# A change to a kernel

A Trainium2 kernel in Tile. Each change is traced through the code before it is run; then its result is given, and at the end why.

## The inputs

From the reference program:

~~~python
D_MODEL = 2048
BATCH = 1
SEQ = 256
DEPTH = 1
A_HEADS = 4
A_DK = 256
A_DV = 512
B_HEADS = 16
B_DK = 128
B_DV = 128
CONV_K = 5
CHUNK = 64
N_BRANCH = 2
D_FF = -(-8 * D_MODEL // (3 * 256)) * 256
EPS = 1e-6
ADA_SCALE = 0.5
A_QK = A_HEADS * A_DK
A_V = A_HEADS * A_DV
B_QKV = 2 * B_HEADS * B_DK + B_HEADS * B_DV
B_V = B_HEADS * B_DV
IN_SIZES = (
    A_QK,
    A_QK,
    A_V,
    A_V,
    2 * A_HEADS,
    2 * A_HEADS,
    B_QKV,
    B_V,
    2 * B_HEADS,
    2 * B_HEADS,
    N_BRANCH * D_MODEL,
)
IN_SPLITS = tuple(int(s) for s in np.cumsum(IN_SIZES)[:-1])
D_IN = int(sum(IN_SIZES))
kernel_name = 'hybrid_mlstm_gdn_bidir_block'
_drawn_inputs = setup_inputs
def setup_inputs(seed: int = 0) -> dict:
    key = jax.random.key(seed)
    ks = jax.random.split(key, 24)
    f32 = jnp.float32
    nrm = lambda k, shape, s: jax.random.normal(k, shape, f32) * s
    gain = lambda k, shape: 1.0 + 0.02 * jax.random.normal(k, shape, f32)
    dt = jnp.exp(jax.random.uniform(ks[10], (DEPTH, 2, B_HEADS), f32, np.log(1e-3), np.log(1e-1)))
    return {
        'x': nrm(ks[0], (BATCH, SEQ, D_MODEL), 1.0),
        'c': nrm(ks[1], (BATCH, D_MODEL), 1.0),
        'ada_w': nrm(ks[2], (DEPTH, D_MODEL, 6 * D_MODEL), ADA_SCALE * D_MODEL ** -0.5),
        'ada_b': nrm(ks[3], (DEPTH, 6 * D_MODEL), 0.02),
        'norm_mix_w': gain(ks[4], (DEPTH, D_MODEL)),
        'w_in': nrm(ks[5], (DEPTH, D_MODEL, D_IN), D_MODEL ** -0.5),
        'mlstm_b_i': nrm(ks[6], (DEPTH, 2, A_HEADS), 0.1),
        'mlstm_b_f': jnp.linspace(3.0, 6.0, A_HEADS, dtype=f32) + nrm(ks[7], (DEPTH, 2, A_HEADS), 0.1),
        'mlstm_norm_w': gain(ks[8], (DEPTH, A_V)),
        'gdn_conv_w': nrm(ks[9], (DEPTH, CONV_K, B_QKV), CONV_K ** -0.5),
        'gdn_A_log': jnp.log(jax.random.uniform(ks[11], (DEPTH, 2, B_HEADS), f32, 1.0, 16.0)),
        'gdn_dt_bias': dt + jnp.log(-jnp.expm1(-dt)),
        'gdn_norm_w': gain(ks[12], (DEPTH, B_V)),
        'w_branch_a': nrm(ks[13], (DEPTH, A_V, D_MODEL), A_V ** -0.5),
        'w_branch_b': nrm(ks[14], (DEPTH, B_V, D_MODEL), B_V ** -0.5),
        'w_out': nrm(ks[15], (DEPTH, D_MODEL, D_MODEL), D_MODEL ** -0.5),
        'norm_ffn_w': gain(ks[16], (DEPTH, D_MODEL)),
        'w_gate_up': nrm(ks[17], (DEPTH, D_MODEL, 2 * D_FF), D_MODEL ** -0.5),
        'w_down': nrm(ks[18], (DEPTH, D_FF, D_MODEL), D_FF ** -0.5),
        'norm_final_w': gain(ks[19], (D_MODEL,)),
    }
def setup_inputs(seed=0):
    import zlib
    import numpy as np
    out = dict(_drawn_inputs(seed))
    spreads = {}
    factors = {'norm_mix_w': 8.0,
     'mlstm_b_i': 8.0,
     'mlstm_norm_w': 8.0,
     'gdn_A_log': 3.093,
     'gdn_norm_w': 8.0,
     'norm_ffn_w': 8.0,
     'norm_final_w': 2.913}
    for name, (base, spread) in spreads.items():
        noise = np.random.default_rng([zlib.crc32(name.encode()), seed]).standard_normal(out[name].shape)
        drawn = base * np.exp(spread * noise) if base else spread * noise
        out[name] = __import__('jax').numpy.asarray(drawn.astype(out[name].dtype))
    for name, factor in factors.items():
        out[name] = (out[name] * factor).astype(out[name].dtype)
    return out
~~~

## The kernel

This version passes the check below. Parts that the changes do not touch are left out, as marked.

~~~python
from contextlib import ExitStack
import numpy as np
import concourse.bass as bass
import concourse.tile as tile
from concourse import mybir
from concourse._compat import with_exitstack
F32 = mybir.dt.float32
F32R = mybir.dt.float32r
AF = mybir.ActivationFunctionType
ALU = mybir.AluOpType
PSUM = bass.MemoryType.PSUM
P = 128
T = 256
D = 2048
KB = D // P
EPS = 1e-6
NH_A, DK_A, DV_A = 4, 256, 512
# ... lines 18 to 26 left out
PK_MNW = 128
PK_GNW = 144
PK_CONV = 160
PK_GB = 400
PK_ALOG = 401
PK_N = 402
CS_D = 0
CS_ID = 128
CS_SGN = 384
CS_OWN = 385
CS_NEXT = 389
CS_HALF = 393
CS_EVEN = 395
CS_ODD = 396
CS_N = 397
@with_exitstack
def hybrid_block(ctx: ExitStack, tc: tile.TileContext, xr, nfr, crow, pk_d, cst_d, ada2, ada4, win0, winb, wint, wba, wbb, wo, wgu, wd, out, dbg=None):
    nc = tc.nc
    V, S, G, PE = nc.vector, nc.scalar, nc.gpsimd, nc.tensor
    def pool(stack, name, bufs=1, **kw):
        return stack.enter_context(tc.tile_pool(name=name, bufs=bufs, **kw))
    cp = pool(ctx, "cp")
    st = pool(ctx, "st")
# ... lines 50 to 56 stand in the diff
        return p.tile([P, KB, T], dt, tag="b16", name=name)
    def order(ins, yes=True):
        return tc.keep_in_program_order(ins) if yes else ins
    def gps(name):
        return g_ps.tile([P, 512], F32, tag="g", name=name)
    row_c = crp.tile([P, D + 2], F32, name="crow")
    pk = cp.tile([P, PK_N], F32, name="pk")
    cst = cp.tile([P, CS_N], F32, name="cst")
    cp.tile([P, 20], F32, name="edge")
    c1 = st.tile([1, D], F32, tag="raw", bufs=3, name="c1")
    S.dma_start(c1, crow.unsqueeze(0))
    S.dma_start(cst[:, CS_ID : CS_ID + P], cst_d[:, CS_ID : CS_ID + P])
    pkn = cp.tile([P, KB], F32, name="pkn")
    S.dma_start(pkn, pk_d[:, PK_NMIX : PK_NFFN])
    S.dma_start(cst[:, CS_SGN:], cst_d[:, CS_SGN:])
    ident = cst[:, CS_ID : CS_ID + P]
    sgn = cst[:, CS_SGN : CS_SGN + 1]
    ones = cp.tile([P, P], F32, name="ones")
    V.memset(ones, 1.0)
    ones1 = ones[:, 0:1]
    onesr = cp.tile([P, P], F32R, name="onesr")
    V.tensor_copy(onesr, ones)
    mods = cp.tile([P, 2, 2, KB], F32R, name="mods")
# ... lines 80 to 84 left out
        pc_ = acc_ps.tile([P, 512], F32, tag="acc", name=f"crow{g}")
# ... lines 86 to 88 left out
    def ask():
        part, b = unasked.pop(0)
        home = homes.pop(0)
        raw = home.tile([P, D], F32, tag="ada", name=f"ada{part}_{b}")
        order(nc.sync.dma_start(raw, ada4[part - 2, b]))
        asked.append([part, b, raw, home, 0])
    def add():
        part, b, raw, home, _ = asked.pop(0)
        homes.append(home)
        c = (part - 2) * KB + b
        order(V.scalar_tensor_tensor(raw, raw, 1.0, row_c[:, :D], ALU.mult, ALU.mult, accum_out=mod[:, c : c + 1]))
        if b == KB - 1:
            c, o = slice((part - 2) * KB, (part - 1) * KB), PK_ADAB + part * KB
            V.tensor_tensor(mod[:, c], mod[:, c], pk[:, o : o + KB], ALU.add)
# ... lines 103 to 105 left out
        return st.tile(shape, F32, tag="raw", bufs=3, name=name)
# ... lines 107 to 113 left out
    owed, held = [0], [False]
    def sums(n=1):
        while n and (unasked or asked):
            if not asked:
                ask()
            add()
            n -= 1
    def pump():
# ... lines 122 to 127 left out
        if asked and owed[0] and asked[0][-1] > 2 and not held[0]:
            owed[0] = 0
            add()
        if more:
            ask()
    def fjob(name, src, done):
        ps = acc_ps.tile([P, 512], F32, tag="acc", name=f"acc_{name}")
# ... lines 135 to 137 left out
        for k0 in range(0, KB, 8):
            wh = st.tile([P, 8, P], F32R, tag="wh", bufs=3, name=f"wh_{name}_{k0}")
            wl = st.tile([P, 8, P], F32R, tag="wl", bufs=3, name=f"wl_{name}_{k0}")
            S.activation(wh, raw[:, k0 : k0 + 8], AF.Copy)
# ... lines 142 to 149 left out
            if k0:
                done(o.rearrange("p (c h) -> p h c", h=2))
# ... lines 152 to 154 left out
    def tjob(name, chunks, xh, xl, done, early=0, by_token=None, steps=1, parts=((0, slice(0, 512)), (1, slice(0, 512)))):
        raws = {}
        def halves(u, k0):
# ... lines 158 to 160 left out
            wh = st.tile([P, 2, 512], F32R, tag="wh", bufs=3, name=f"wh_{name}_{u}_{k0}")
            wl = st.tile([P, 2, 512], F32R, tag="wl", bufs=3, name=f"wl_{name}_{u}_{k0}")
            order(S.activation(wh, raws[u][:, k0 : k0 + 2], AF.Copy), early)
# ... lines 164 to 168 left out
        for i, q in enumerate(todo[:early]):
            made.append(halves(*q))
            if steps > 1 or i == early - 1:
                yield True
        ps = [acc_ps.tile([P, 512], F32, tag="acc", name=f"acc_{name}_{t}") for t in range(2)]
# ... lines 174 to 176 left out
        for n, (u, k0) in enumerate(todo):
# ... lines 178 to 186 left out
            if k0:
                if u == len(chunks) - 1:
                    done(ps)
            yield True
            if early and steps > 1:
                if n + early < len(todo):
                    made.append(halves(*todo[n + early]))
                yield True
        if by_token:
            w = [halves(len(chunks) - 1, k0) for k0 in (0, 2)]
            by_token()
            for i, (t, part) in enumerate(parts):
                if i > 1:
                    ps.append(acc_ps.tile([P, 512], F32, tag="acc", name=f"acc_{name}_{i}"))
# ... lines 201 to 208 left out
                done(t, ps[i], part)
# ... lines 210 to 214 left out
    def fill(n=1):
        while n and fills:
            if next(fills[0], None):
# ... lines 218 to 220 left out
    def split(hi, lo, v):
        S.activation(hi, v, AF.Copy)
# ... lines 223 to 225 left out
    mT = cp.tile([P, 2, 2, 8], F32, name="mT")
# ... lines 227 to 232 left out
    mb_d = [tc.dram_tile([P, 2, 512], F32, name=f"mb_d{g}") for g in range(4)]
    ob_d = [tc.dram_tile([4, P, T], F32, name=f"ob_d{g}") for g in range(4)]
# ... lines 235 to 238 left out
    evp = pool(sa, "evp", side="right")
    fr = pool(sf, "fr", side="right")
    Dm = cst[:, CS_D : CS_D + 384]
# ... lines 242 to 246 left out
    for i in range(NP_):
        pd = fr.tile([P, T + 4], F32, name=f"pad{i}")
        G.memset(pd, 0.0)
        pads.append(pd)
    als = {}
    def decay_load(h):
        al = als[h] = fr.tile([P, 2, T + 8], F32, tag="al", bufs=2, name=f"al{h}")
        order(G.memset(al[:, :, 0:8], 0.0))
        order(G.dma_start(al[:, :, 8:], alpha_d[:, h].partition_broadcast(P)))
    def gdn_conv(h, j, ps, pin=False):
        if j == 0:
            kq = fr.tile([P, 2, T], F32, tag="kq", bufs=2, name=f"kq{h}")
            vf = fr.tile([P, T], F32, tag="vf", bufs=2, name=f"vf{h}")
# ... lines 260 to 262 left out
        kq, vf = parts[h]
# ... lines 264 to 267 left out
        if ps is not None:
            S.activation(pd[:, 2 : T + 2].rearrange("p (h c) -> p h c", h=2), ps, AF.Copy)
        settle(1)
        cv = fr.tile([P, T], F32, tag="cv", bufs=2, name=f"cv{h}_{j}")
        S.activation(cv, pd[:, 2 : T + 2], AF.Copy, scale=w[2])
        for i in (0, 1, 3, 4):
            order(V.scalar_tensor_tensor(cv, pd[:, i : i + T], w[i], cv, ALU.mult, ALU.add), pin)
# ... lines 275 to 278 left out
        behind.append(end)
    szs = {}
    def keep(dst, fn, name):
        def done(ps):
            ev = evp.tile([P, 2, 512], F32, tag="ev", bufs=1, name=f"ev_{name}")
# ... lines 284 to 286 left out
        return done
    def keep_f(dst, name):
        def done(ps):
            ev = evp.tile([P, T], F32, tag="evf", bufs=2, name=f"ev_{name}")
            S.activation(ev.rearrange("p (h c) -> p h c", h=2), ps, AF.Copy)
            S.dma_start(dst, ev)
        return done
    def z_job(g, early=0):
        def done(ps):
            szs[g] = evp.tile([P, 2, 512], F32, tag="sz", bufs=1, name=f"sz{g}")
            for t in range(2):
                S.activation(szs[g][:, t], ps[t], AF.Silu)
        return tjob(f"z{g}", [wint[g, u] for u in range(4)], hh, hl, done, early)
# ... lines 300 to 303 left out
    def a_vo(i, h):
        return tjob(
            f"{'vo'[i]}{h}", [wint[4 + 4 * i + h, u] for u in range(4)], hh, hl,
            keep((v_d, o_d)[i][h], (AF.Copy, AF.Sigmoid)[i], f"{'vo'[i]}{h}"),
        )
    def m_job(i, g):
        return tjob(
            f"m{'ab'[i]}{g}", [wint[12 + 4 * i + g, u] for u in range(4)], hh, hl,
            keep((ma_d, mb_d)[i][g], AF.Sigmoid, f"m{'ab'[i]}{g}"),
# ... lines 313 to 316 left out
    def evict(o):
        if o <= 3 * GRP:
            S.activation(pads[(o - 1) % NP_][:, 2 : T + 2], first[o], AF.Copy)
    def gates(w0, zz, first):
        evict(1)
        order(V.tensor_scalar(zz, first[0], pk[:, PK_GB : PK_GB + 1], sgn, ALU.add, ALU.mult))
# ... lines 323 to 326 left out
        order(S.activation(u, u, AF.Exp, scale=-1.0))
# ... lines 328 to 332 left out
        order(V.tensor_scalar(den, u, 2.0, None, ALU.add))
# ... lines 334 to 336 left out
        G.memset(tr, 0.0)
# ... lines 338 to 347 left out
        for c in (15, 13, 11, 9):
            V.scalar_tensor_tensor(poly, poly, 2.0 / c, s2, ALU.add, ALU.mult)
# ... lines 350 to 352 left out
        for c in (7, 5, 3):
            V.scalar_tensor_tensor(poly, poly, 2.0 / c, s2, ALU.add, ALU.mult)
        V.scalar_tensor_tensor(poly, poly, 2.0, u, ALU.add, ALU.mult)
        sp = w0.tile([P, T], F32, name="sp")
        V.scalar_tensor_tensor(sp, zz, 0.0, poly, ALU.max, ALU.add)
        V.tensor_scalar(sp, sp, ea, -1.0, ALU.mult, ALU.mult)
        def factors():
            order(S.activation(s2[32:64], sp[32:64], AF.Exp))
            G.dma_start(alpha_d.rearrange("d h t -> (d h) t"), s2[32:64])
            decay_load(0)
        behind.append(factors)
# ... lines 364 to 367 left out
        G.memset(mm[64:72], 0.0)
        R = slice(64, 72)
        V.tensor_tensor_scan(mm[R, 0, 1:], fi[R], zz[R], 0.0, ALU.add, ALU.max)
        V.tensor_tensor_scan(mm[R, 1, 0:T][:, ::-1], fi[R, ::-1], zz[R, ::-1], 0.0, ALU.add, ALU.max)
        ex = w0.tile([P, 2, 3, T], F32, name="ex")
        for v, (cur, prev) in enumerate(((mm[R, 0, 1:], mm[R, 0, 0:T]), (mm[R, 1, 0:T], mm[R, 1, 1:]))):
            V.tensor_tensor(ex[R, v, 0], fi[R], prev, ALU.add)
            V.tensor_tensor(ex[R, v, 0], ex[R, v, 0], cur, ALU.subtract)
            V.tensor_scalar(ex[R, v, 1], cur, -1.0, None, ALU.mult)
            V.tensor_tensor(ex[R, v, 2], zz[R], cur, ALU.subtract)
            yield
        def weights():
            order(S.activation(ex[R], ex[R], AF.Exp))
            for v in range(2):
                r0 = 64 + 4 * v
                G.dma_start(mal_d[v], ex[r0 : r0 + 4, v, 0])
        behind.append(weights)
        gdn_conv(1, 0, None)
        yield
        V.tensor_copy(tr[R], ex[R, :, 2])
        V.tensor_copy(tr[96:104], ex[R, :, 1])
        ev0 = w0.tile([P, D + 2], F32, tag="ra", bufs=5, name="ev0")
        for j in range(3):
            S.activation(ev0[:, j * T : (j + 1) * T], first[13 + j], AF.Copy)
        S.dma_start(kq_d[0][0:3].rearrange("j p t -> p j t"), ev0[:, : 3 * T].rearrange("p (j t) -> p j t", j=3))
        gdn_conv(1, 1, None)
        yield
        ptr = gps("ptr")
        for v in range(2):
            for t in range(2):
                c0 = (v * 2 + t) * P
                PE.transpose(ptr[:, c0 : c0 + P], tr[:, v, t * P : (t + 1) * P], ident)
# ... lines 400 to 406 stand in the diff
        w0 = pool(s0, "w0")
        x = w0.tile([P, KB, T], F32, name="x")
        ss = w0.tile([P, 2], F32, name="ssx")
        rows = w0.tile([P, T], F32, name="rows")
        xt = []
        for t in range(2):
            xt.append(w0.tile([P, D + 2], F32, tag="ra", bufs=5, name=f"xt{t}"))
            order(nc.sync.dma_start(xt[t][:, :D], xr[:, t]))
        junk = hl.rearrange("p b t -> p (b t)")
        c_row(0)
        order(S.activation(junk[:, :D], xt[0][:, :D], AF.Square, accum_out=ss[:, 0:1]))
        for g in (1, 2, 3):
            c_row(g)
        order(V.scalar_tensor_tensor(junk[:, D : 2 * D], xt[1][:, :D], 1.0, xt[1][:, :D], ALU.mult, ALU.mult, accum_out=ss[:, 1:2]))
        order(S.activation(ss, ss, AF.Sqrt, bias=epsc, scale=1.0 / D))
        def spans(b):
            return (slice(0, 1024), slice(1024, D + 2)) if b == KB - 1 else (slice(0, D + 2),)
        def loads(b):
            ra = [w0.tile([P, D + 2], F32, tag="ra", bufs=5, name=f"ra{b}_{i}") for i in range(2)]
            raw = st.tile([P, N0, P], F32, tag="raw", bufs=3, name=f"raw0_{b}")
            for i in range(2):
                for c in spans(b):
                    order(nc.sync.dma_start(ra[i][:, c], ada2[b, :, i, c]))
# ... lines 430 to 433 left out
        def scale(b, ra):
# ... lines 435 to 437 left out
        def summed(b, rows, f, m):
            cs = spans(b)
            for i, c in enumerate(cs):
                order(V.scalar_tensor_tensor(rows[:, c], rows[:, c], f, row_c[:, c], ALU.mult, ALU.mult, accum_out=m[:, i : i + 1]))
            if len(cs) > 1:
                order(V.tensor_tensor(m[:, 0:1], m[:, 0:1], m[:, 1:2], ALU.add))
# ... lines 444 to 446 left out
        m2 = scale(0, ra)
        order(V.reciprocal(ss, ss))
        dg = w0.tile([P, T], F32, name="dgx")
        for t in range(2):
            order(V.tensor_scalar(dg[:, t * P : (t + 1) * P], ident, ss[:, t : t + 1], None, ALU.mult))
        summed(0, ra[1], 1.0, m2[:, 1])
        for b2 in range(KB // 2):
            px = gps(f"pxx{b2}")
            for e in range(2):
                for t in range(2):
                    order(PE.transpose(px[:, e * T + t * P : e * T + (t + 1) * P], xt[t][:, (2 * b2 + e) * P : (2 * b2 + e + 1) * P], ident))
            order(S.activation(x[:, 2 * b2 : 2 * b2 + 2], px.rearrange("p (e t) -> p e t", e=2), AF.Copy))
        prow = acc_ps.tile([P, 512], F32, tag="acc", name="prow")
        order(PE.matmul(prow[:, :T], ones, dg, start=True, stop=True))
        order(S.activation(rows, prow[:, :T], AF.Copy))
        order(S.activation(w0.tile([P, 1], F32, name="warm"), ones1, AF.Exp))
        banks = [acc_ps.tile([P, 512], F32, tag="acc", name=f"first{i}") for i in range(4)]
# ... lines 464 to 468 left out
        for b in range(KB):
            if b:
                ra, raw = loads(b)
                m2 = scale(b, ra)
# ... lines 473 to 476 left out
            order(S.activation(x[:, b], x[:, b], AF.Identity, scale=m2[:, 0, 0:1], bias=m2[:, 1, 0:1]))
            order(S.activation(hh[:, b], x[:, b], AF.Copy))
# ... lines 479 to 483 left out
            for o in range(N0 if b < KB - 1 else 4):
                PE.matmul(
                    first[o], raw[:, o], x[:, b], start=b == 0 and o % 2 == 0, stop=b == KB - 1 and o % 2 == 1
                )
        wh = [st.tile([P, 8, P], F32R, tag="wh", bufs=3, name=f"wh_first{i}") for i in range(2)]
        wl = [st.tile([P, 8, P], F32R, tag="wl", bufs=3, name=f"wl_first{i}") for i in range(2)]
        for o0 in range(4, N0, 4):
            w = [a[o0 // 8][:, o0 % 8 : o0 % 8 + 4] for a in (wh, wl)]
            order(S.activation(w[0], raw[:, o0 : o0 + 4], AF.Copy))
            order(V.tensor_tensor(w[1], raw[:, o0 : o0 + 4], w[0].bitcast(F32), ALU.subtract))
            for o in range(o0, o0 + 4):
                PE.matmul(first[o], w[0][:, o - o0], hh[:, KB - 1], start=False, stop=False)
                PE.matmul(first[o], w[0][:, o - o0], hl[:, KB - 1], start=False, stop=False)
                PE.matmul(first[o], w[1][:, o - o0], hh[:, KB - 1], start=False, stop=o % 2 == 1)
        nc.sync.dma_start(pk, pk_d)
        zz = w0.tile([P, T], F32, name="zz")
        opened = gates(w0, zz, first)
        next(opened)
        silu = behind.pop()
        zj = z_job(0, 2)
        next(zj)
        behind.append(silu)
        fills[:] = [zj] + rest
# ... lines 507 to 512 stand in the diff
    ccs = [bk.tile([P, 2, 2, P], F32, name=f"cc{i}") for i in range(NB)]
    R = bk.tile([P, 2, 8, 32], F32, name="R")
    X = bk.tile([P, 2, 8, 2, 32], F32, name="X")
    UL = bk.tile([P, 2, 8, P], F32, name="UL")
    for a in ccs + [X, UL]:
        G.memset(a, 0.0)
    uus = {}
    def gdn_phase1(h):
        settle()
        kq, vf = parts.pop(h)
        al = als.pop(h)
# ... lines 524 to 536 stand in the diff
        S.activation(kh, kq, AF.Copy)
        V.tensor_tensor(kl, kq, kh.bitcast(F32), ALU.subtract)
        sq = fr.tile([P, 2, T], F32, tag="sqkq", bufs=1, name=f"sqkq{h}")
        S.activation(sq, kq, AF.Square)
        vps = gps(f"vps{h}")
        for t in range(2):
            PE.transpose(vps[:, t * P : (t + 1) * P], vf[:, t * P : (t + 1) * P], ident)
        for c in range(4):
            PE.matmul(
                vps[:, 256 + c : 257 + c], sq[:, c // 2, (c % 2) * P : (c % 2 + 1) * P], ones1, start=True, stop=True
# ... lines 547 to 553 stand in the diff
        nn = fr.tile([P, 8], F32, tag="nn", bufs=2, name=f"nn{h}")
        S.activation(nn[:, 0:4], vps[:, 256:260], AF.Sqrt, bias=epsc)
        V.reciprocal(r4, nn[:, 0:4])
        V.tensor_tensor(nn[:, 4:6], r4[:, 0:2], r4[:, 0:2], ALU.mult)
        beta = bT[:, :, h::16]
        sg3, ns3 = (a.rearrange("p (t d) -> p t d", t=2) for a in (sig, nsg))
        rk2 = nn[:, 4:6].unsqueeze(2).broadcast_to([P, 2, 2])
        V.tensor_tensor(sg3, beta, rk2, ALU.mult)
        V.tensor_scalar(nsg, sig, -1.0, None, ALU.mult)
        vv = bk.tile([P, 2, P], F32, tag="vv", bufs=NB, name=f"vv{h}")
        for t in range(2):
            S.activation(vv[:, t], vps[:, t * P : (t + 1) * P], AF.Copy, scale=nn[:, t : t + 1])
        mi = fr.tile([P, 4, P], F32, tag="mi", bufs=1, name=f"mi{h}")
        mb = fr.tile([P, 2, P], F32, tag="mb", bufs=1, name=f"mb{h}")
        gg = bk.tile([P, 2, P], F32, tag="gg", bufs=NB, name=f"gg{h}")
        at = bk.tile([P, 2, 384], F32, tag="at", bufs=NB, name=f"at{h}")
        for t in range(2):
            ks = gps(f"ks{h}_{t}")
            c = slice(t * P, (t + 1) * P)
            mh, ml_ = (a.rearrange("p j t -> p t j") for a in (kh, kl))
            PE.matmul(ks, kh[:, 0, c], mh, start=True, stop=False)
            PE.matmul(ks, kh[:, 0, c], ml_, start=False, stop=False)
            PE.matmul(ks, kl[:, 0, c], mh, start=False, stop=True)
            kk, qk = (a for a in (ks.rearrange("p (t j) -> p j t", j=2)[:, j] for j in range(2)))
            dg = kk[:, t * P : (t + 1) * P]
            fdiag = dec[:, 0, 0:P] if t == 0 else dec[:, 0, 256:384]
            bdiag = dec[:, 1, 256:384] if t == 0 else dec[:, 1, P:256]
            V.scalar_tensor_tensor(mi[:, t], dg, ns3[:, t, 0:1], fdiag, ALU.mult, ALU.mult)
            V.scalar_tensor_tensor(mb[:, t], dg, ns3[:, t, 1:2], bdiag, ALU.mult, ALU.mult)
            if t == 0:
                V.tensor_tensor(gg[:, 0], kk[:, P:], dec[:, 0, P:256], ALU.mult)
                V.tensor_tensor(at[:, 0, 0:256], qk, dec[:, 0, 0:256], ALU.mult)
                V.tensor_tensor(at[:, 1, 256:384], qk[:, 0:P], dec[:, 1, 256:384], ALU.mult)
            else:
                V.tensor_tensor(gg[:, 1], kk[:, 0:P], dec[:, 1, 0:P], ALU.mult)
                V.tensor_tensor(at[:, 0, 256:384], qk[:, P:], dec[:, 0, 256:384], ALU.mult)
                V.tensor_tensor(at[:, 1, 0:256], qk, dec[:, 1, 0:256], ALU.mult)
# ... lines 591 to 595 left out
        for b in range(4):
            order(G.dma_start(
# ... lines 598 to 602 left out
        order(G.dma_start(uus[g][16 * hl_ : 16 * hl_ + 16], inst))
# ... lines 604 to 606 left out
        def corners():
            for b in range(4):
                r0, c0 = 32 * b, 32 * (b ^ 1)
                order(S.activation(cc[r0 : r0 + 32, 0, :, c0 : c0 + 32], (mb if b % 2 else mi)[r0 : r0 + 32, 0:2, c0 : c0 + 32], AF.Copy))
            for b in range(2):
                r0, c0 = 64 * b, 64 * (b ^ 1)
                order(S.activation(cc[r0 : r0 + 64, 1, :, c0 : c0 + 64], (mb if b else mi)[r0 : r0 + 64, 0:2, c0 : c0 + 64], AF.Copy))
        behind.append(corners)
        heads[h] = (cc, gg, at, vv, r4, sg3)
        yield
    def gdn_invert(g):
# ... lines 618 to 620 left out
        def store(rows):
            for e in range(GRP):
                G.dma_start(inv[e, :, rows], uu[16 * e : 16 * e + 16, rows])
# ... lines 624 to 626 left out
        for i in range(30, 0, -1):
# ... lines 628 to 635 left out
            order(V.tensor_tensor(uu[:, 0:i, i + 1 :], uu[:, 0:i, i + 1 :], t3, ALU.add))
# ... lines 637 to 643 left out
    def gdn_blocks(g):
        cg = bk.tile([P, 2, 512], F32, tag="uu", bufs=1, name=f"cg{g}")
        for b in range(4):
            G.dma_start(cg[32 * b : 32 * b + 32, 0], inv_d[g][:, b].rearrange("j x i -> j (x i)"))
# ... lines 648 to 650 left out
        def mix(dst, a, ca, b, cb):
            order(V.tensor_scalar(dst, b, cb, None, ALU.mult))
            order(V.scalar_tensor_tensor(dst, a, ca, dst, ALU.mult, ALU.add))
# ... lines 654 to 656 left out
        for i, ab in enumerate(((Ft, Bt), (B_, F_))):
            for b in range(4):
                r = slice(32 * b, 32 * b + 32)
                order(S.activation(X[r, i, :, b % 2], ab[b // 2][r], AF.Copy))
            yield
        for i, a in enumerate((F_, B_)):
            for b in range(4):
# ... lines 664 to 666 left out
                else:
                    order(S.activation(UL[r, i, :, r], a[r], AF.Copy))
            yield
    def gdn_phase2(g, p):
        hd = [heads.pop(4 * g + 2 * p + e) for e in range(2)]
        te = [(t, e) for t in range(2) for e in range(2)]
        hs = slice(2 * p, 2 * p + 2)
# ... lines 674 to 678 left out
        for i, (t, e) in enumerate(te):
# ... lines 680 to 687 left out
        for i, (t, e) in enumerate(te):
# ... lines 689 to 692 left out
        S.activation(X4[32:64, 1, :, hs, 0], m4(E_[32:64]), AF.Copy)
        S.activation(X4[64:96, 1, :, hs, 1], m4(E_[64:96]), AF.Copy)
        S.activation(X4[32:64, 0, :, hs, 0], m4(Et[0:32]), AF.Copy)
        S.activation(X4[64:96, 0, :, hs, 1], m4(Et[96:128]), AF.Copy)
# ... lines 697 to 699 left out
        for i, (t, e) in enumerate(te):
# ... lines 701 to 706 left out
        for b in range(4):
            c = 32 * (b ^ 1)
            S.activation(UL4[32 * b : 32 * b + 32, b % 2, :, hs, c : c + 32], m4(E_[32 * b : 32 * b + 32]), AF.Copy)
        yield
        p4 = gps(f"p4_{g}_{p}")
        for i, (t, e) in enumerate(te):
            PE.matmul(p4[:, i * 64 : (i + 1) * 64], pt1[:, i], X[:, 1, 4 * t + 2 * p + e], start=True, stop=True)
        S.activation(UL4[0:64, 0, :, hs, 64:128], m4(p4[0:64, 0 : 2 * P]), AF.Copy)
        V.tensor_copy(UL4[64:128, 1, :, hs, 0:64], m4(p4[64:128, 0 : 2 * P]))
# ... lines 716 to 719 left out
        def apply(name, rhs, t0, t1):
# ... lines 721 to 724 left out
            for e in range(2):
                sg3 = hd[e][5]
                S.activation(z[:, e, t0], ps[:, e, 0], AF.Copy, scale=sg3[:, t0, 0:1])
                S.activation(z[:, e, 2 + t1], ps[:, e, 1], AF.Copy, scale=sg3[:, t1, 1:2])
# ... lines 729 to 732 left out
            for i in range(2):
                PE.matmul(pb[:, e, i], hd[e][1][:, i], z[:, e, 3 * i], start=True, stop=True)
            V.tensor_tensor(r[:, e], hd[e][3][:, ::-1], pb[:, e], ALU.subtract)
        yield
        apply("pc", lambda e: r[:, e], 1, 0)
        yield
        po2 = gps(f"po_{g}_{p}")
        px = gps(f"px_{g}_{p}")
        for e in range(2):
            at, zz_ = hd[e][2], z[:, e]
            po = po2[:, 2 * e * P : 2 * (e + 1) * P]
            PE.matmul(po[:, 0:P], at[:, 0, 0:P], zz_[:, 0], start=True, stop=False)
            PE.matmul(po[:, 0:P], at[:, 1, 256:384], zz_[:, 2], start=False, stop=False)
            PE.matmul(po[:, 0:P], at[:, 1, 0:P], zz_[:, 3], start=False, stop=True)
            PE.matmul(po[:, P : 2 * P], at[:, 0, P:256], zz_[:, 0], start=True, stop=False)
            PE.matmul(po[:, P : 2 * P], at[:, 0, 256:384], zz_[:, 1], start=False, stop=False)
            PE.matmul(po[:, P : 2 * P], at[:, 1, P:256], zz_[:, 3], start=False, stop=True)
        ons = gdn_norm(g, p, po2, [hd[e][4][:, 2:4] for e in range(2)])
        yield
        settle(only="scaled")
        for e, on in enumerate(ons):
            h, hl_ = 4 * g + 2 * p + e, 2 * p + e
            for t in range(2):
# ... lines 756 to 762 stand in the diff
    def gdn_norm(g, p, po2, rqs):
        ons = [bk.tile([P, 2, P], F32, tag="on", bufs=2, name=f"on{g}_{p}_{e}") for e in range(2)]
        so = bk.tile([P, 3, 2, 2], F32, tag="so", bufs=2, name=f"so{g}_{p}")
        te = [(e, t) for e in range(2) for t in range(2)]
        for e in range(2):
            V.tensor_tensor(so[:, 1, e], rqs[e], rqs[e], ALU.mult)
        for e, t in te:
            S.activation(ons[e][:, t], po2[:, (2 * e + t) * P : (2 * e + t + 1) * P], AF.Square, accum_out=so[:, 0, e, t : t + 1])
        V.tensor_tensor(so[:, 1], so[:, 1], so[:, 0], ALU.mult)
        sz = szs[g]
        def scaled():
            order(S.activation(so[:, 1], so[:, 1], AF.Sqrt, bias=epsc, scale=1.0 / (DK_B * DK_B)))
            V.reciprocal(so[:, 1], so[:, 1])
            for e in range(2):
                V.scalar_tensor_tensor(so[:, 2, e], rqs[e], DK_B**-0.5, so[:, 1, e], ALU.mult, ALU.mult)
            for e, t in te:
                c = (2 * p + e) * P
                V.scalar_tensor_tensor(
                    ons[e][:, t], po2[:, (2 * e + t) * P : (2 * e + t + 1) * P], so[:, 2, e, t : t + 1], sz[:, t, c : c + P], ALU.mult, ALU.mult
                )
        behind.append(scaled)
        return ons
    def steps(*gens):
        gens = list(gens)
        while gens:
            gens = [g for g in gens if next(g, "end") != "end"]
            if gens:
                yield
    def drive(gen, n=2):
        for _ in gen:
            fill(n)
    def stream(h0):
        todo = []
        def piece():
            for q in list(todo):
                q[0] -= 1
                if not q[0]:
                    todo.remove(q)
                    next(heads1[q[1]])
        for h in range(h0, min(h0 + 2, NH_B)):
            for j in range(3):
                for _ in b_job(h, j):
                    piece()
                    yield True
            todo += [[2, h], [4, h]]
        while todo:
            fill(1)
            piece()
            yield True
        while True:
# ... lines 813 to 818 stand in the diff
        for d in range(2):
            order(load.dma_start(bc[:, d], mal_d[d, h].partition_broadcast(P)), h < 2)
        kq = mp.tile([P, 4, T], F32, tag="mkq", bufs=3, name=f"mkq{h}")
        order(load.dma_start(kq, kq_d[h].rearrange("j p t -> p j t")), h < 2)
        yield
        dec = mp.tile([P, 2, 384], F32, tag="mdec", bufs=2, name=f"mdec{h}")
        af, ab = bc[:, 0], bc[:, 1]
        order(V.tensor_tensor_scan(dec[:, 0, 0:256], af, Dm[:, 128:384], 0.0, ALU.mult, ALU.add))
        order(V.tensor_tensor_scan(dec[:, 0, 256:384], af[:, P:], ident, 0.0, ALU.mult, ALU.add))
        order(V.tensor_tensor_scan(dec[:, 1, 0:256][:, ::-1], ab[:, ::-1], Dm[:, 0:256][:, ::-1], 0.0, ALU.mult, ALU.add))
        order(V.tensor_tensor_scan(
            dec[:, 1, 256:384][:, ::-1], ab[:, 0:P][:, ::-1], ident[:, ::-1], 0.0, ALU.mult, ALU.add
        ))
        psc = gps(f"psc{h}")
        for t in range(2):
            for b in range(2):
                PE.matmul(
                    psc[:, t * T : (t + 1) * T],
                    kq[:, b, t * P : (t + 1) * P],
                    kq[:, 2 + b],
                    start=b == 0,
                    stop=b == 1,
                )
# ... lines 842 to 845 left out
        V.scalar_tensor_tensor(dec[:, 0, 0:256], s_0, e0(0, 0), dec[:, 0, 0:256], ALU.mult, ALU.mult)
        V.scalar_tensor_tensor(dec[:, 0, 256:384], s_1[:, P:], e0(0, 1), dec[:, 0, 256:384], ALU.mult, ALU.mult)
        V.scalar_tensor_tensor(dec[:, 1, 0:256], s_1, e0(1, 1), dec[:, 1, 0:256], ALU.mult, ALU.mult)
        V.scalar_tensor_tensor(dec[:, 1, 256:384], s_0[:, 0:P], e0(1, 0), dec[:, 1, 256:384], ALU.mult, ALU.mult)
        yield
        so = ml.tile([P, 2, DV_A], F32, tag="so", bufs=2, name=f"sgo{h}")
        G.dma_start(so, o_d[h])
        src = {
            (0, 0): [(dec[:, 0, 0:P], 0)],
            (0, 1): [(dec[:, 0, P:256], 0), (dec[:, 0, 256:384], 1)],
            (1, 0): [(dec[:, 1, 256:384], 0), (dec[:, 1, 0:P], 1)],
            (1, 1): [(dec[:, 1, P:256], 1)],
        }
        pd_ = gps(f"pden{h}")
        for (d, t), terms in src.items():
            for i, (w, s) in enumerate(terms):
                PE.matmul(pd_[:, 2 * t + d : 2 * t + d + 1], w, ones1, start=i == 0, stop=i == len(terms) - 1)
        dn = ml.tile([P, 2, 2], F32, tag="dn", bufs=2, name=f"dn{h}")
        S.activation(dn, pd_[:, 0:4].rearrange("p (t d) -> p t d", t=2), AF.Abs)
        for d in range(2):
            V.tensor_tensor(dn[:, :, d], dn[:, :, d], mT[:, d, :, 4 * d + h], ALU.max)
        V.reciprocal(dn, dn)
        hs = ml.tile([P, 2, DV_A], F32, tag="hs", bufs=2, name=f"hs{h}")
        sq = ml.tile([P, DV_A], F32, tag="sqh", bufs=2, name=f"sqh{h}")
        ss = ml.tile([P, 2], F32, tag="ssh", bufs=2, name=f"ssh{h}")
        yield
        for t in range(2):
            pn = []
            for d in range(2):
                ph = gps(f"ph{h}_{t}_{d}")
                terms = src[d, t]
# ... lines 877 to 885 stand in the diff
        for t in range(2):
            V.scalar_tensor_tensor(hs[:, t], hs[:, t], ss[:, t : t + 1], so[:, t], ALU.mult, ALU.mult)
        yield
        for e2 in range(2):
            px = gps(f"pxa{h}_{e2}")
            for e in range(2):
                f = 2 * e2 + e
                for t in range(2):
                    PE.transpose(px[:, e * T + t * P : e * T + (t + 1) * P], hs[:, t, f * P : (f + 1) * P], ident)
                b = 4 * h + f
                c = pk[:, PK_MNW + b : PK_MNW + b + 1]
                pe_ = px[:, e * T : (e + 1) * T]
                S.activation(hah[:, b], pe_, AF.Copy, scale=c)
                V.scalar_tensor_tensor(hal[:, b], pe_, c, hah[:, b].bitcast(F32), ALU.mult, ALU.subtract)
        yield
    heads1 = {h: gdn_phase1(h) for h in range(NH_B)}
    after = (0, 1, 2, 1, 2, 2, 2, 2, 4, 0)
    last = (0, 1, 2, 1, 2, 2, 1, 1, 3, 0)
    second = (0, 2, 2, 1, 2, 2, 2, 2, 3, 0)
    for pair in ((0, 1), (2, 3)):
        for h in pair:
            if h >= 2:
                for j in range(3):
                    gdn_conv(h, j, None)
                fill(2)
        for n, _ in enumerate(steps(*(heads1[h] for h in pair))):
            fill(3 + n)
    ada_parts(2, 3, 4)
    def invert(g):
        gen = gdn_invert(g)
        next(gen)
        fill(4 if g else 6)
        for _ in gen:
            fill(1)
    invert(0)
    for g in range(4):
        blocks = gdn_blocks(g)
        next(blocks)
        fill(7 if g else 8)
        next(blocks)
        fill(1)
        pairs = [gdn_phase2(g, p) for p in range(2)]
        if g == 3:
            settle()
            sf.close()
            mq["pool"] = pool(sq_, "mq", side="right")
# ... lines 932 to 937 stand in the diff
            for n in range(1, 10):
                held[0] = n < 4
                if p == 0:
                    next(blocks, None)
                next(pairs[p], None)
                if g == 3 and n == (8, 4)[p]:
                    next(first2[p])
                for _ in range(last[n] if g == 3 else second[n] if p else after[n]):
                    next(pieces)
            for _ in pairs[p]:
                pass
            if g < 3:
                while 4 * g + 2 * p + 5 not in heads:
                    next(pieces)
        if g < 3:
            fills.insert(0, z_job(g + 1))
            every[0] = owed[0] = 0
# ... lines 955 to 979 stand in the diff
        nc.sync.dma_start(gt, ma_d[g])
        def done(ps):
            c = slice(g * 512, (g + 1) * 512)
            for t in range(2):
                V.tensor_tensor(gt[:, t], gt[:, t], ps[t], ALU.mult)
                V.tensor_tensor(mg[:, t, c], mg[:, t, c], gt[:, t], ALU.add)
        return tjob(f"ya{g}", [wba[g, u] for u in range(4)], hah, hal, done)
    def merged(g, mgh, mgl):
        for e2 in range(2):
            px = gps(f"pxm{g}_{e2}")
            for e in range(2):
                f = 2 * e2 + e
                for t in range(2):
                    PE.transpose(
                        px[:, e * T + t * P : e * T + (t + 1) * P], mg[:, t, g * 512 + f * P : g * 512 + (f + 1) * P], ident
                    )
            b = 4 * g + 2 * e2
            split(mgh[:, b : b + 2], mgl[:, b : b + 2], px.rearrange("p (e t) -> p e t", e=2))
# ... lines 998 to 1014 stand in the diff
    sa.close()
    sd = ExitStack()
    pool(sd, "edgeD", side="right").tile([P, 48], F32, name="edgeD")
    bigD = pool(sd, "bigD", 2, side="right")
    mgp = pool(sd, "mgp", side="right")
    hah, hal = big(bigD, F32R, "hah"), big(bigD, F32R, "hal")
    mg = mgp.tile([P, 2, D], F32, name="mg")
    mq["pool"] = pool(sm_, "mr")
    fills[:] = [y_bs()]
    fill(3)
    o_split(3, o4s[3])
    fill(2)
    drive(cores, 3)
    every[0] = 1
    drive(steps(mlstm(2), mlstm(3)), 3)
    fill(1000)
    mgh, mgl = big(bigC, F32R, "mgh"), big(bigC, F32R, "mgl")
    sm_.close()
    sr_ = ExitStack()
    sr = pool(sr_, "sr")
    homes.append(sr)
    every[0] = 3
    gm = sr.tile([P, D], F32, name="gm")
    dgs = {}
    def row_diag(part, g, rp):
# ... lines 1040 to 1045 left out
        for i in range(2):
            V.tensor_tensor(
                dg[:, i], ident.unsqueeze(1).broadcast_to([P, 4, P]),
                ms[:, i, 4 * g : 4 * g + 4].bitcast(F32).unsqueeze(2).broadcast_to([P, 4, P]), ALU.mult,
            )
    def row_spread(part, g, dst):
# ... lines 1052 to 1055 left out
        S.activation(woven(dst[:, g * 512 : (g + 1) * 512]), pr.rearrange("p (c h) -> p c h", h=2), AF.Copy)
    for g in range(4):
        for i, _ in enumerate(y_a(g)):
# ... lines 1059 to 1068 left out
    for _ in range(2):
        next(o_first)
    merged(3, mgh, mgl)
    sw = ExitStack()
# ... lines 1073 to 1077 left out
    def residual(t, g, ps, gate, ss, rp, hold=False, part=slice(0, 512), acc=None, new=slice(0, 512), between=None):
        c = slice(g * 512 + part.start, g * 512 + part.stop)
        n = slice(g * 512 + new.start, g * 512 + new.stop)
        tm = rp.tile([P, 512], F32, tag="tm", bufs=2, name=f"tm{ss.name}_{t}_{g}_{part.start}")
# ... lines 1082 to 1084 left out
        order(V.tensor_tensor(x1[:, t, c], x1[:, t, c], tm[:, part], ALU.add), hold)
        order(S.activation(tm[:, new], x1[:, t, n], AF.Square, accum_out=ss[:, t, g : g + 1] if acc is None else acc), hold)
    def root():
        order(S.activation(rs1[:, 2:3], ones1, AF.Sqrt))
    def means(ss, rs):
        order(V.tensor_reduce(rs[:, 3:5], ss[:, :, 0:3], mybir.AxisListType.X, ALU.add))
        order(V.tensor_scalar(rs[:, 3:5], rs[:, 3:5], 1.0 / D, EPS, ALU.mult, ALU.add))
    def token_root(rs, t, part=None):
        order(S.activation(rs[:, t : t + 1], rs[:, part or 5 + t :][:, :1], AF.Sqrt, bias=rs[:, 3 + t : 4 + t], scale=1.0 / D))
# ... lines 1094 to 1103 left out
    def gate_done(j):
        def done(ps):
# ... lines 1106 to 1108 left out
        return done
    def gate(j):
        return tjob(f"gt{j}", [wgu[j, 0, u] for u in range(4)], Late("h"), Late("l"), gate_done(j), 0 if j else 2, steps=2)
    gt0 = gate(0)
    affn = xp.tile([P, KB], F32, name="affn")
    sh = ExitStack()
    hp = pool(sh, "hp", side="right")
    def normed(q, t, parts, eng):
# ... lines 1117 to 1119 left out
        if eng is G:
            G.tensor_scalar(o, i, ss1[:, t, 3:4], None, ALU.mult)
        elif eng is V:
            order(V.tensor_scalar(o, i, rs1[:, t : t + 1], None, ALU.mult))
        else:
            order(S.activation(o, i, AF.Copy, scale=rs1[:, t : t + 1]))
    left, right = slice(0, 256), slice(256, 512)
    def last_o(t, ps, part):
        sq = rs1[:, 5 + t : 6 + t]
        if not t:
            residual(0, 3, ps, gm, ss1, wp, True, acc=sq)
            token_root(rs1, 0)
        elif part == left:
            residual(1, 3, ps, gm, ss1, wp, True, acc=sq, new=left)
        else:
            def first_tile():
                order(V.scalar_tensor_tensor(rs1[:, 4:5], sq, 1.0 / D, rs1[:, 4:5], ALU.mult, ALU.add))
# ... lines 1137 to 1141 left out
    def front_o():
        next(gt0)
        means(ss1, rs1)
    def done_o(g, *a):
        if g == 3:
            last_o(*a)
        else:
            for t, ps in enumerate(a[0]):
                residual(t, g, ps, gm, ss1, wp)
    for g in range(4):
        if g == 3:
            root()
        for i, _ in enumerate(o_job(g, front_o if g == 3 else None) if g else o_first, 0 if g else 2):
            if g == 3 and i == 3:
# ... lines 1156 to 1158 left out
                V.scalar_tensor_tensor(
                    affn, mod[:, 2 * KB : 3 * KB], 1.0, pk[:, PK_NFFN : PK_NFFN + KB], ALU.add, ALU.mult
                )
    if dbg is not None and "x1" in dbg:
        G.dma_start(dbg["x1"], x1)
# ... lines 1164 to 1166 left out
    sc.close()
# ... lines 1168 to 1174 left out
    def block(b):
        px = gps(f"pxn{b}")
        for t in range(2):
            f = b % 4 * P
            order(PE.transpose(px[:, t * P : (t + 1) * P], xns[b // 4][:, t, f : f + P], ident))
        hfs[b] = hp.tile([P, T], F32, tag="hf", bufs=2, name=f"hf{b}")
        f, m = affn[:, b : b + 1], mod[:, KB + b : KB + b + 1]
        def scaled():
            if b % 2 and b > 2:
                order(S.activation(hfs[b], px[:, 0:T], AF.Identity, scale=f, bias=m))
            else:
                order(V.tensor_scalar(hfs[b], px[:, 0:T], f, m, ALU.mult, ALU.add))
        def high():
            if b % 2 and b > 2:
                order(S.activation(hfh[:, b], hfs[b], AF.Copy))
            else:
                order(S.activation(hfh[:, b], px[:, 0:T], AF.Identity, scale=f, bias=m))
# ... lines 1192 to 1206 left out
    order(S.activation(ss1[:, :, 3], rs1[:, 0:2], AF.Copy))
# ... lines 1208 to 1213 left out
    pair(2, lambda: next(gt0))
    for t in range(2):
        normed(1, t, slice(0, 512), G)
    for b in range(2, KB, 2):
        next(gt0)
        if b + 2 < KB:
            pair(b + 2, lambda: next(gt0))
        else:
            next(gt0)
        if b % 4 == 0 and b < 12:
            for t in range(2):
                normed(b // 4 + 1, t, slice(0, 512), G)
    next(gt0)
    every[0] = 8
    for j in range(FB // 4):
# ... lines 1229 to 1232 left out
        for e2 in range(2):
            px = gps(f"pxf{j}_{e2}")
            for e in range(2):
                f = 2 * e2 + e
                for t in range(2):
                    PE.transpose(px[:, e * T + t * P : e * T + (t + 1) * P], sg[:, t, f * P : (f + 1) * P], ident)
# ... lines 1239 to 1251 left out
    def finish(t):
# ... lines 1253 to 1255 left out
        for g in (2, 0, 3, 1):
# ... lines 1257 to 1261 left out
            else:
                order(S.activation(o, o, AF.Copy, scale=r))
# ... lines 1264 to 1269 left out
    for g in range(4):
        c = slice(g * 512, (g + 1) * 512)
        def done_d(*a, g=g):
# ... lines 1273 to 1275 left out
            else:
                for t, ps in enumerate(a[0]):
# ... lines 1278 to 1292 left out
def _arrays(x, c, ada_w, ada_b, norm_mix_w, w_in, mlstm_b_i, mlstm_b_f, mlstm_norm_w, gdn_conv_w,
# ... lines 1294 to 1320 left out
    for h in range(NH_B):
        for s in (1, 0, 2):
            parts.append(col(6160 + s * 2048 + h * P))
# ... lines 1324 to 1355 left out
def kernel(**inputs):
# ... lines 1357 to 1360 left out
    args = [
        nc.dram_tensor(name, a.shape, mybir.dt.from_np(a.dtype), kind="ExternalInput").ap() for name, a in arrays.items()
    ]
    args.append(nc.dram_tensor("outT", (P, 2, D), F32, kind="ExternalOutput").ap())
# ... lines 1365 to 1369 left out
~~~

## The check

Each version is built for the chip and then run in the instruction-level simulator with its race detector on. The run must end, and the outputs must be finite and agree with the reference within bounds. A version can fail by a data race, a semaphore race, a deadlock, NaN or inf, wrong values, a read of memory that it has not written, or a refusal by the build. The simulator fills memory that was never written with NaN and refuses most reads of bytes that still belong to an earlier tile. Tile gives a tile its slot at its first write; tiles of one tag take their slots in the order in which the code first writes them, while other ready work may be reordered; a deadlock over slots is found when the kernel is built.

## Change 1, to the kernel above

~~~diff
--- before.py
+++ after.py
@@ -50,7 +50,7 @@
     rows_p = pool(ctx, "rows")
     acc_ps = pool(ctx, "acc_ps", 4, space=PSUM)
     g_ps = pool(ctx, "g_ps", 4, space=PSUM)
-    sa, sx, sf = ExitStack(), ExitStack(), ExitStack()
+    sa, sc, sx, sf = ExitStack(), ExitStack(), ExitStack(), ExitStack()
     crp = pool(ctx, "crp")
     bigA = pool(sa, "bigA", 2, side="right")
     def big(p, dt, name):
@@ -400,7 +400,7 @@
         V.tensor_copy(bT, ptr[:, 0 : 2 * P].rearrange("p (t c) -> p t c", t=2)[:, :, 0:32])
         ptv = ptr.rearrange("p (v t c) -> p v t c", v=2, t=2)
         V.tensor_scalar(eT, ptv[:, :, :, 64:72], DK_A**-0.5, None, ALU.mult)
-        V.tensor_copy(mT, ptv[:, :, :, 96:104])
+        order(V.tensor_copy(mT, ptv[:, :, :, 96:104]))
         gdn_conv(1, 2, None)
         yield
     with ExitStack() as s0:
@@ -507,6 +507,7 @@
         constants()
         for i, _ in enumerate(opened):
             fill(2 if i in (2, 3, 4, 6, 8, 9, 10) else 1)
+    obp = pool(sc, "obp")
     bk = pool(sx, "bk")
     own, nxt, half = cst[:, CS_OWN : CS_OWN + 4], cst[:, CS_NEXT : CS_NEXT + 4], cst[:, CS_HALF : CS_HALF + 2]
     even, odd = cst[:, CS_EVEN : CS_EVEN + 1], cst[:, CS_ODD : CS_ODD + 1]
@@ -524,13 +525,13 @@
         dec = fr.tile([P, 2, 384], F32, tag="dec", bufs=1, name=f"dec{h}")
         def decay():
             af, ab = al[:, 0, 8:], al[:, 1, 8:]
-            V.tensor_tensor_scan(dec[:, 0, 0:256], af, Dm[:, 128:384], 0.0, ALU.mult, ALU.add)
+            order(V.tensor_tensor_scan(dec[:, 0, 0:256], af, Dm[:, 128:384], 0.0, ALU.mult, ALU.add), not h)
             V.tensor_tensor_scan(dec[:, 0, 256:384], af[:, P:], ident, 0.0, ALU.mult, ALU.add)
             V.tensor_tensor_scan(dec[:, 1, 0:256][:, ::-1], ab[:, ::-1], Dm[:, 0:256][:, ::-1], 0.0, ALU.mult, ALU.add)
             V.tensor_tensor_scan(
                 dec[:, 1, 256:384][:, ::-1], ab[:, 0:P][:, ::-1], ident[:, ::-1], 0.0, ALU.mult, ALU.add
             )
-        if h >= 4:
+        if h:
             decay()
         kh = fr.tile([P, 2, T], F32R, tag="kqh", bufs=1, name=f"kqh{h}")
         kl = fr.tile([P, 2, T], F32R, tag="kql", bufs=1, name=f"kql{h}")
@@ -547,7 +548,7 @@
             )
         yield
         settle()
-        if h < 4:
+        if not h:
             decay()
         sm = bk.tile([P, 12], F32, tag="sm", bufs=NB + 1, name=f"sm{h}")
         r4, sig, nsg = sm[:, 0:4], sm[:, 4:8], sm[:, 8:12]
@@ -756,7 +757,7 @@
                 PE.transpose(px[:, (2 * e + t) * P : (2 * e + t + 1) * P], on[:, t], ident)
         for e in range(2):
             h, hl_ = 4 * g + 2 * p + e, 2 * p + e
-            obt = evp.tile([P, T], F32, tag="evf", bufs=2, name=f"obt{h}")
+            obt = obp.tile([P, T], F32, tag="obt", bufs=2, name=f"obt{h}")
             S.activation(obt, px[:, e * T : (e + 1) * T], AF.Copy, scale=pk[:, PK_GNW + h : PK_GNW + h + 1])
             S.dma_start(ob_d[g][hl_], obt)
         yield
@@ -813,6 +814,10 @@
             fill(1)
             yield True
     mq, sq_ = {}, ExitStack()
+    def o_load(g, home):
+        o4 = home.tile([P, 4, T], F32, tag="o4", bufs=2 if g else 1, name=f"o4_{g}")
+        G.dma_start(o4, ob_d[g].rearrange("h p t -> p h t"))
+        return o4
     def mlstm(h):
         mp, load = mq["pool"], G
         bc = mp.tile([P, 2, T], F32, tag="bc", bufs=2, name=f"bc{h}")
@@ -877,9 +882,9 @@
                 for i, (w, s) in enumerate(terms):
                     PE.matmul(ph, w, vt[:, s], start=i == 0, stop=i == len(terms) - 1)
                 pn.append(ph)
-            S.activation(hs[:, t], pn[0], AF.Copy, scale=dn[:, t, 0:1])
-            V.scalar_tensor_tensor(hs[:, t], pn[1], dn[:, t, 1:2], hs[:, t], ALU.mult, ALU.add)
-            S.activation(sq, hs[:, t], AF.Square, accum_out=ss[:, t : t + 1])
+            order(S.activation(hs[:, t], pn[0], AF.Copy, scale=dn[:, t, 0:1]), h < 2)
+            order(V.scalar_tensor_tensor(hs[:, t], pn[1], dn[:, t, 1:2], hs[:, t], ALU.mult, ALU.add), h < 2)
+            order(S.activation(sq, hs[:, t], AF.Square, accum_out=ss[:, t : t + 1]), h < 2)
             yield
         S.activation(ss, ss, AF.Sqrt, bias=epsc, scale=1.0 / DV_A)
         V.reciprocal(ss, ss)
@@ -932,6 +937,7 @@
             first2 = [mlstm(h) for h in range(2)]
             for c in first2:
                 next(c)
+            o4s = [o_load(0, mq["pool"])]
         every[0] = 1
         for p in range(2):
             pieces = stream(4 * g + 2 * p + 4)
@@ -955,25 +961,25 @@
             invert(g + 1)
     settle()
     sx.close()
-    sc, sm_ = ExitStack(), ExitStack()
+    sm_ = ExitStack()
     pool(sc, "edgeC").tile([P, 56], F32, name="edgeC")
     bigC = pool(sc, "bigC", 2)
     gtp = pool(sc, "gtp")
     ml = pool(sm_, "ml")
     obh, obl = big(bigC, F32R, "obh"), big(bigC, F32R, "obl")
-    def o_load(g):
-        o4 = ml.tile([P, 4, T], F32, tag="o4", bufs=2, name=f"o4_{g}")
-        G.dma_start(o4, ob_d[g].rearrange("h p t -> p h t"))
-        return o4
     def o_split(g, o4):
         order(S.activation(obh[:, 4 * g : 4 * g + 4], o4, AF.Copy))
         order(V.tensor_tensor(obl[:, 4 * g : 4 * g + 4], o4, obh[:, 4 * g : 4 * g + 4].bitcast(F32), ALU.subtract))
     def y_b(g):
         gt = gtp.tile([P, 2, 512], F32, tag="gt", bufs=2, name=f"gtb{g}")
-        nc.sync.dma_start(gt, mb_d[g])
         def done(ps):
             for t in range(2):
                 V.tensor_tensor(mg[:, t, g * 512 : (g + 1) * 512], gt[:, t], ps[t], ALU.mult)
+        for n, x in enumerate(by(g, done)):
+            if n == 2:
+                order(nc.sync.dma_start(gt, mb_d[g]))
+            yield x
+    def by(g, done):
         return tjob(f"yb{g}", [wbb[g, u] for u in range(4)], obh, obl, done)
     def y_a(g):
         gt = gtp.tile([P, 2, 512], F32, tag="gt", bufs=2, name=f"gta{g}")
@@ -998,17 +1004,19 @@
     def y_bs():
         for g in range(4):
             yield from y_b(g)
-    o4s = [o_load(g) for g in range(2)]
+    o4s.append(o_load(1, ml))
     every[0] = owed[0] = 0
     held[0] = False
     cores = steps(*first2)
     fill(1)
     next(cores)
     fill(2)
+    next(cores)
     for g in range(2):
         o_split(g, o4s[g])
-        o4s.append(o_load(g + 2))
-        next(cores)
+        o4s.append(o_load(g + 2, ml))
+        if not g:
+            next(cores)
     o_split(2, o4s[2])
     fill(1000)
     sq_.close()
~~~

### Trace

1. The hunks, in order.
- H1: the `sc` ExitStack is created at the top instead of after `sx.close()`.
- H2: the `mT` copy is wrapped in `order`.
- H3: new pool `obp` in stack `sc`, left side, opened just before `bk`.
- H4, H5: `decay()` runs before the first yield for h ≥ 1 (was h ≥ 4) and after it only for h = 0; its first scan is ordered for h = 0. Touches tag `dec` (bufs=1) and `al` (bufs=2).
- H6: `obt` moves from `evp` tag `evf` to `obp` tag `obt`, bufs=2.
- H7: `o_load(g, home)`, tag `o4`, bufs 1 for g = 0, else 2.
- H8: three `hs`/`sq` instructions of `mlstm` ordered for h < 2.
- H9: `o_load(0, mq["pool"])` traced inside `if g == 3`, reading `ob_d[0]`.
- H10: `y_b` becomes a generator; the `gt` DMA follows the third yield of the job.
- H11: `o4s`, `o_split` and `next(cores)` re-interleaved.

2. H1, H3, pool nesting. Left-side order: `w0` (closed with `s0`), `obp` (sc), `bk` (sx), `sx.close()`, `edgeC`, `bigC`, `gtp` (sc), `ml`, `mr` (sm_), `sm_.close()`, `sr` (sr_), `wp` (sw), `sw.close()`, `sr_.close()`, `sc.close()`. `bk` opens after `obp` and closes before the other `sc` pools open, so the nesting holds. `obp` is 2 × 256 × 4 = 2048 bytes per partition, held until `sc.close()`. The total cannot be formed: several pools' tiles are in lines left out.

3. H6. `S.activation(obt, px[...])` writes all T columns, then `S.dma_start(ob_d[g][hl_], obt)` reads them. Two slots, two tiles per `gdn_phase2`, each released by its DMA. The last use is at g = 3, before `sx.close()`, with `obp` open.

4. H7, H9. `ob_d[0][0..3]` are written by `gdn_phase2(0, 0)` and `(0, 1)`, drained by `for _ in pairs[p]` at g = 0, so the load at g = 3 follows its writers. The tile is 4096 bytes in `mq`, opened after `sf.close()` freed `fr`. Is it read before `mq` closes? `o_split(0, o4s[0])` is traced before `sq_.close()`. The bufs values 1 and 2 belong to different pools, `mq` and `ml`. The DMA is F32 DRAM to F32 SBUF on GpSimd, legal.

5. H11, tag `o4` in `ml`, two slots. o4_1 takes slot A. g = 0: split o4_0, load o4_2 into slot B. g = 1: split o4_1, then load o4_3, which waits for A, freed by the split just traced. `o4s` is [0, 1, 2, 3], so `o_split(2, o4s[2])` and `o_split(3, o4s[3])` index correctly. `ob_d[3]` is complete by the end of the g loop. `next(cores)` ran 1 + 2 = 3 times before; now 1 + 1 + 1 = 3. Both `o_split(0)` and `(1)` come one step later, and `obh` is first read by `y_bs`, started after `fill(1000)`; `o_split(3)` keeps its place.

6. H10. `done` reads `gt` at `if k0: if u == len(chunks) - 1: done(ps)`. With four chunks and k0 in (0, 2), as `halves` shows, that is n = 7, the last of 8 steps; `early=0` adds no leading yields. The DMA is traced at n = 2, before `done`. Slots: gtb0, gtb1, then gtb2 waits for `done` of g = 0, traced a whole job earlier. `by` is resolved at the first `next`, after its definition. Every yielded value is passed on, so `fill` sees the same stream.

7. H4, H5, is `al` written in time? `decay_load(0)` is inside `factors`, flushed through `behind`. The call for later heads is in lines left out. `al = als.pop(h)` stands at the head of `gdn_phase1` and is unchanged, and `decay_load` writes the memset and DMA together with setting `als[h]`. So `al{h}` is written before either position of `decay()`.

8. H4, H5, tag `dec`, one slot, heads 0 and 1. `steps(heads1[0], heads1[1])` calls `next` on each in turn.
- Round 1: head 0 runs to its first yield; `dec0` is declared, not written (`if h:` false). Head 1 runs to its first yield and now writes `dec1`.
- Round 2: head 0 writes `dec0`, then reads it in the `ks` loop. Head 1 then reads `dec1`.
First writes in code order: `dec1`, `dec0`. `dec1` takes the slot, and `dec0` waits until head 1's second part has read `dec1`. In the passing code each head wrote and read `dec` within its own round-2 part.

9. Can head 1's second part finish before head 0's? It writes `mi1`, tag `mi`, bufs=1: `V.scalar_tensor_tensor(mi[:, t], dg, ns3[:, t, 0:1], fdiag, ...)`. Head 0's second part writes `mi0` earlier in code, so `mi0` has the slot first. That write reads `fdiag = dec[:, 0, 0:P]` of `dec0`. The chain:
- `mi0`'s first write needs `dec0` written;
- `dec0`'s write needs the `dec` slot, released after all readers of `dec1`;
- one reader of `dec1` is the write of `mi1`;
- `mi1`'s first write comes after `mi0`'s, and after `mi0`'s release.
This is a cycle, and `mb` (bufs=1) forms the same one. No reordering of ready work breaks it, since it rests on tag order and slot count.

10. Does a yield placement undo step 8? The yield before `settle()` is printed, with `if h: decay()` above it and `if not h: decay()` below, so round 1 is as traced. A tension in the passing code: `kh`, `kl` are bufs=1, written in part one of both heads. There `kh0` is written first and read in head 0's part two, which needs nothing that waits for `kh1`, so `kh1` merely waits. The new order adds a second cycle through it: `dec1`'s readers need `ks` of head 1, hence `kh1`, which waits for head 0's `ks` matmuls; those need only `kh0` and PSUM, so this one closes. The `mi` cycle stands.

11. Pair (2, 3). Round 1 writes `dec2` then `dec3`; `dec3` waits for head 2's part two, which reads `dec2` and writes `mi2` first. Slot order is consistent; the scans of `dec3` are unordered (`not h` false), so they may be delayed. No cycle here. For h ≥ 4 nothing changes.

12. H2, H8. The ordered `mT` copy precedes the ordered first scan of `dec0`; `mT` reads `ptr` only. The ordered `hs` instructions follow their `ph` matmuls, and the `o_split` pairs depend only on loads traced earlier, so program order is satisfiable.

13. Weighing. The `dec`/`mi` slot cycle between heads 0 and 1 follows from printed lines and holds on every schedule; a slot deadlock is found at build. A space refusal from the 2048 bytes of `obp` or 4096 bytes in `mq` is possible but cannot be shown. The forecast is a deadlock reported when the kernel is built.

Verdict before the run: it deadlocks (chance of passing: 9 in 100).

### Result

The version deadlocked.

~~~text
DeadlockException: Deadlock detected!
Tile dec0_1236 (needed by I-1319, InstTensorScalarPtr from kernel.py::529) is waiting for a slot of tag 'dec' of pool 'fr' (bufs=1); all of that tag's slots are held by dec1_1250.
Tile kqh3_1630 (needed by I-1632, InstActivation from kernel.py::538) is waiting for a slot of tag 'kqh' of pool 'fr' (bufs=1); all of that tag's slots are held by kqh2_1612.
Tile sqkq3_1634 (needed by I-1635, InstActivation from kernel.py::541) is waiting for a slot of tag 'sqkq' of pool 'fr' (bufs=1); all of that tag's slots are held by sqkq2_1616.
Tile vps2_1618 (needed by I-1619, InstMatmult from kernel.py::544) is waiting for a slot of tag 'g' of pool 'g_ps' (bufs=4); all of that tag's slots are held by ks0_0_1336, ks0_1_1345, ks1_0_1384, ks1_1_1393.
Tile vf4_2535 (needed by I-2723, InstActivation from kernel.py::276) is waiting for a slot of tag 'vf' of pool 'fr' (bufs=2); all of that tag's slots are held by vf2_1492, vf3_1551.
Tile kq5_2777 (needed by I-2786, InstActivation from kernel.py::276) is waiting for a slot of tag 'kq' of pool 'fr' (bufs=2); all of that tag's slots are held by kq3_1550, kq4_2534.
Tile cv5_1_2875 (needed by I-2876, InstActivation from kernel.py::272) is waiting for a slot of tag 'cv' of pool 'fr' (bufs=2); all of that tag's slots are held by cv4_2_2700, cv5_0_2780.
Tile acc_b7_1_3530 (needed by I-3537, InstMatmult from kernel.py::146) is waiting for a slot of tag 'acc' of pool 'acc_ps' (bufs=4); all of that tag's slots are held by acc_b6_2_3354, acc_b7_0_3429, acc_mb1_0_3097, acc_mb1_1_3098.
Tile wh_b7_2_8_3694 (needed by I-3696, InstActivation from kernel.py::141) is waiting for a slot of tag 'wh' of pool 'st' (bufs=3); all of that tag's slots are held by wh_b7_1_0_3533, wh_b7_1_8_3568, wh_b7_2_0_3649.
Tile ada2_6_3833 (needed by I-3834, InstDMACopy from kernel.py::93) is waiting for a slot of tag 'ada' of pool 'rows' (bufs=1); all of that tag's slots are held by ada2_5_3683.
[cut]
~~~

## Trying a fix

Step 9 found it: `dec0_1236` waits for the one `dec` slot of `fr`, held by `dec1_1250`, and the `mi` order closes the cycle. Head 1 must write `dec` after head 0. Moving head 1 back keeps head 0's late scan. The message is cut.

~~~diff
--- before.py
+++ after.py
@@ -532,5 +532,5 @@
                 dec[:, 1, 256:384][:, ::-1], ab[:, 0:P][:, ::-1], ident[:, ::-1], 0.0, ALU.mult, ALU.add
             )
-        if h:
+        if h > 1:
             decay()
         kh = fr.tile([P, 2, T], F32R, tag="kqh", bufs=1, name=f"kqh{h}")
@@ -549,5 +549,5 @@
         yield
         settle()
-        if not h:
+        if h < 2:
             decay()
         sm = bk.tile([P, 12], F32, tag="sm", bufs=NB + 1, name=f"sm{h}")
~~~

Heads 0 and 1 again write and read `dec` in turn, as in the passing kernel, while heads 2 and 3 keep the early scans, whose order matches that of `mi` and `mb`. No tile grows. The risks are faults the deadlock hid in the newly ordered instructions of `mlstm` and `y_b`. Nothing printed shows one, so a pass is likelier than not. Chance of passing: 80 in 100.

The patched version passed the check.

The pass bears out that, with one slot for `dec`, heads 0 and 1 needed the same order for it as for `mi` and `mb`, and it shows that the space and ordering risks named in the forecast did not fail the check; the patched version was not run on a chip. The patch cures the fault. It gives up the early scans of head 1 and keeps those of heads 2 and 3. A second slot for `dec` would break the same cycle, since `dec0` would then not wait for `dec1`; it was not tried, and whether `fr` has the space cannot be told from the printed lines.

## Why change 1 failed

The rule is Tile's: a tile takes its slot at its first write, and tiles of one tag are first written in code order. The kernel before the change ran `decay()` after the yield for `h < 4`, so each of heads 0 and 1 wrote and read `dec` within one part, in the order that `mi` and `mb` also follow. The printed message does not name the link through `mi` and `mb`; it follows from the code.

On a chip. The build stops while the instructions are being ordered, so no program exists and nothing reaches a chip.

The trace in hindsight. The forecast was right. Steps 8 and 9 decided it, and both hold. The message confirms which tile had the slot and does not print the `mi` link.

The message shows `ks` tiles of head 1 holding slots and `kqh2` already in the slot of tag `kqh`, which agrees with step 10: the wait through `kh` closes. The "second cycle" that step 10 names there is only a wait, as that step itself ends by finding. The patched version keeps `decay()` early for heads 2 and 3, supporting step 11, and the rest of the change stands in it, so the space doubt of steps 2 and 13 did not come true.

Steps 2 and 7 rested on left-out lines and said so. Step 6 took k0 in (0, 2) from the `by_token` branch, as `todo` is not printed.

To carry over. When a tile's first write moves across a `yield` in generators that are stepped in turn, list the first writes of each tag, in trace order. Where two tags order the interleaved heads differently, follow what each held tile's release waits for: it is a deadlock only if that chain comes back to the tile that waits for the slot.
